# A change to a kernel

A Trainium2 kernel in raw Bass. Each change is traced through the code before it is run; then its result is given, and at the end why.

## The inputs

From the reference program:

~~~python
D_MODEL = 1024
BATCH = 1
SEQ = 512
DEPTH = 4
DEC_BATCH = 8
DEC_SEQ = 1
PAST_LEN = 4096
PAGE_SIZE = 128
N_MIXERS = 3
N_SCONV_LAYERS = (DEPTH + 2) // 3
N_RWKV_LAYERS = (DEPTH + 1) // 3
N_GLA_LAYERS = DEPTH // 3
CONV_W = 3
RMS_EPS = 1e-6
N_MOD = 6
RWKV_HEAD = 64
RWKV_HEADS = D_MODEL // RWKV_HEAD
RWKV_DECAY_LORA = 64
RWKV_A_LORA = 64
RWKV_GATE_LORA = 128
RWKV_GN_EPS = 64e-5
GLA_HEADS = 4
GLA_DK_TOTAL = D_MODEL // 2
GLA_DV_TOTAL = D_MODEL
GLA_DK = GLA_DK_TOTAL // GLA_HEADS
GLA_DV = GLA_DV_TOTAL // GLA_HEADS
GLA_GATE_RANK = 16
GLA_GATE_NORMALIZER = 16.0
GLA_CHUNK = 64
D_FF = ((8 * D_MODEL // 3 + 127) // 128) * 128
kernel_name = 'hybrid_sconv_rwkv7_gla_convffn_adaln_step'
~~~

The reference program's inputs, by name, type and shape:

~~~text
x_prompt: float32 [1, 512, 1024]
x_sample: float32 [8, 1, 1024]
state_conv_a: float32 [2, 8, 2, 1024]
state_shift_b: float32 [1, 8, 1024]
state_wkv_b: float32 [1, 8, 16, 64, 64]
state_gla_c: float32 [1, 8, 4, 128, 256]
state_conv_ffn: float32 [4, 8, 2, 2816]
c_prompt: float32 [1, 1024]
c_sample: float32 [8, 1024]
ada_w: float32 [4, 1024, 6144]
ada_b: float32 [4, 6144]
norm_g: float32 [4, 4, 1024]
sconv_w_in: float32 [2, 1024, 3072]
sconv_conv_w: float32 [2, 3, 1024]
sconv_w_out: float32 [2, 1024, 1024]
rwkv_mu: float32 [1, 6, 1024]
rwkv_w_rkv: float32 [1, 3, 1024, 1024]
rwkv_w0: float32 [1, 1024]
rwkv_w1: float32 [1, 1024, 64]
rwkv_w2: float32 [1, 64, 1024]
rwkv_a0: float32 [1, 1024]
rwkv_a1: float32 [1, 1024, 64]
rwkv_a2: float32 [1, 64, 1024]
rwkv_g1: float32 [1, 1024, 128]
rwkv_g2: float32 [1, 128, 1024]
rwkv_k_k: float32 [1, 1024]
rwkv_k_a: float32 [1, 1024]
rwkv_r_k: float32 [1, 16, 64]
rwkv_lnx_w: float32 [1, 1024]
rwkv_lnx_b: float32 [1, 1024]
rwkv_w_o: float32 [1, 1024, 1024]
gla_w_in: float32 [1, 1024, 3072]
gla_wa1: float32 [1, 1024, 16]
gla_wa2: float32 [1, 16, 512]
gla_ba: float32 [1, 512]
gla_onorm_g: float32 [1, 256]
gla_w_o: float32 [1, 1024, 1024]
ffn_w_up: float32 [4, 1024, 5632]
ffn_conv_w: float32 [4, 3, 2816]
ffn_conv_b: float32 [4, 2816]
ffn_w_down: float32 [4, 2816, 1024]
~~~

## The kernel

This version passes the check below. Parts that the changes do not touch are left out, as marked.

~~~python
import math
from contextlib import ExitStack
import concourse.bass as bass
from concourse import mybir
F32 = mybir.dt.float32
F32R = mybir.dt.float32r
ALU = mybir.AluOpType
ACT = mybir.ActivationFunctionType
AX = mybir.AxisListType
P = 128
D = 1024
TP = 512
NS = 8
T = TP + NS
HALF = T // 2
KT = D // P
DFF = 2816
FT = DFF // P
NSEQ = 1 + NS
MODT = 6 * KT
GT = 3 * KT
GW = 2 + TP + 3 * NS
CWD = GW - 2
EPS = 1e-6
HD = 64
NCH = TP // HD
RWKV_GN_EPS = 64e-5
DECAY = -math.exp(-0.5)
LEVELS = (2, 4, 8, 16, 32)
GH = 4
GDV = 256
GC = P
NGC = TP // GC
SPAN_G = (NGC - 1) * GC
G_LEVELS = (64, 32, 16, 8, 4, 2, 1)
SCW = 5 * HD
NG = 4
# ... lines 38 to 43 stand in the diff
VEC_STEP = 3
QUAD = 32
X0 = 1
DOWN_K = ((0, 8), (8, 7), (15, 7))
def ds(i, n):
    return bass.ds(i, n)
def trunk_kernel(nc, A, O, depth):
    ctx = ExitStack()
    with ctx:
        cursor = [(nc.sbuf_base + 63) // 64 * 64]
        def at(name, shape, dt, offset):
            return nc.alloc_sbuf_tensor_at(name, shape, dt, offset=offset)
        def sb(name, shape, dt=F32):
            n = 4
            for s in shape[1:]:
                n *= s
            off = cursor[0]
            cursor[0] = (off + n + 31) // 32 * 32
            return at(name, shape, dt, off)
        h = sb("h", [P, KT, T])
        u_off = cursor[0]
        u_hi = sb("u_hi", [P, KT, T], F32R)
        u_lo = sb("u_lo", [P, KT, T], F32R)
        proj = at("proj", [P, KT, T], F32, u_off)
        big_off = cursor[0]
        hid_hi = sb("hid_hi", [P, FT, T], F32R)
        hid_lo = sb("hid_lo", [P, FT, T], F32R)
        w_raw_at = cursor[0]
        w_raw = sb("w_raw", [P, 2, KT, P])
        w_hi_at = cursor[0]
        w_hi = sb("w_hi", [P, 2, KT, P], F32R)
        w_lo = sb("w_lo", [P, 2, KT, P], F32R)
        ada_raw = sb("ada_raw", [P, 2, ADA_W])
        vecs = sb("vecs", [P, 7 * P])
        mod_m = sb("mod_m", [P, GT, NSEQ])
        mod_f = sb("mod_f", [P, GT, NSEQ])
        cT = sb("cT", [P, KT, QUAD])
        acc_at = cursor[0]
        acc_sb = sb("acc_sb", [P, 2 * P])
        ident = sb("ident", [P, P])
        ones = sb("ones", [P, QUAD])
        eps_col = sb("eps_col", [P, 1])
        std_at = cursor[0]
        std = sb("std", [P, T])
        rstd = sb("rstd", [P, T])
        gate_at = cursor[0]
        gate = sb("gate", [P, 2, GW])
        conv = sb("conv", [P, 2, GW])
# ... lines 92 to 188 left out
        normed = prod
# ... lines 190 to 195 left out
        xs_rows = at("xs_rows", [NS, D], F32, big_off + 4096 + 16384)
        c_rows = at("c_rows", [NSEQ, D], F32, big_off + 8192 + 16384)
        mod_rows = at("mod_rows", [P, 2, P], F32, big_off + 28672)
        ada_pro = [at(f"ada_pro{i}", [P, KT, PRO_T * P], F32,
                      (big_off + 32768 + i * 16384) if i < 3 else u_off + (i - 3) * 16384) for i in range(5)]
        y_rows = at("y_rows", [P, 5, D], F32, big_off)
        bank = [ctx.enter_context(nc.psum_tensor(f"bank{i}", [P, 512], F32)) for i in range(8)]
        tile_ps = [(bank[0], bank[1]), (bank[2], bank[3])]
        ss_ps = (bank[4], bank[5])
        st_ps, acc_ps, ada_ps, tail_ps = bank[4], bank[6][:, 2 * P:4 * P], bank[6], bank[7]
        sums_ps = bank[4]
        rstd_ps = (bank[5][:, 0:SPAN], bank[7][:, P:P + TG])
        def sem(name):
            return ctx.enter_context(nc.semaphore(name))
        consts_ready = sem("consts_ready")
        rows_loaded = sem("rows_loaded")
        pro_turned = sem("pro_turned")
        x_copied = sem("x_copied")
        vecs_loaded = sem("vecs_loaded")
        small_copied = sem("small_copied")
        w_loaded = [sem(f"w_loaded{i}") for i in range(2)]
        hi_done = sem("hi_done")
        lo_done = sem("lo_done")
        block_done = sem("block_done")
        tile_free = [sem(f"tile_free{i}") for i in range(2)]
        ada_loaded = [sem(f"ada_loaded{i}") for i in range(2)]
        pro_mod_mm, pro_mod_copied = sem("pro_mod_mm"), sem("pro_mod_copied")
        ada_pro_loaded = [sem(f"ada_pro_loaded{i}") for i in range(GT // PRO_T)]
        ada_used = sem("ada_used")
        acc_copied, mod_mm = sem("acc_copied"), sem("mod_mm")
        mod_ready = sem("mod_ready")
        st_loaded = [sem(f"st_loaded{i}") for i in range(2)]
        st_turned = sem("st_turned")
        st_zeroed = sem("st_zeroed")
        st_placed = sem("st_placed")
        gate_ready = sem("gate_ready")
        conv_done = sem("conv_done")
        silu_done = sem("silu_done")
        hid_ready = sem("hid_ready")
        tail_copied = sem("tail_copied")
        tail_turned = sem("tail_turned")
        rows_copied = sem("rows_copied")
        rows_out = [sem(f"rows_out{i}") for i in range(2)]
        sq_done = sem("sq_done")
        sq_used = sem("sq_used")
        ss_done = sem("ss_done")
        std_done = sem("std_done")
# ... lines 243 to 248 stand in the diff
        sum_ready = sem("sum_ready")
        y_turned = sem("y_turned")
        y_left = sem("y_left")
        y_right = sem("y_right")
        outs_done = sem("outs_done")
        dve_step = sem("dve_step")
        pool_step = sem("pool_step")
        wa2_loaded, gz_mm, gz_done, ggate_done = sem("wa2_loaded"), sem("gz_mm"), sem("gz_done"), sem("ggate_done")
        gS_loaded, gargs_ready, gexp_done, gq_ready = (sem("gS_loaded"), sem("gargs_ready"), sem("gexp_done"),
                                                       sem("gq_ready"))
        gkkeys_built, g_turned, g_copied = sem("gkkeys_built"), sem("g_turned"), sem("g_copied")
        g_pool_done, gsample_ready = sem("g_pool_done"), sem("gsample_ready")
        glevel_ready, glevel_mm, glevel_put = sem("glevel_ready"), sem("glevel_mm"), sem("glevel_put")
        gkv_mm, gs_ready, gs_o_mm, gs_o_copied, gs_out = (sem("gkv_mm"), sem("gs_ready"), sem("gs_o_mm"),
                                                          sem("gs_o_copied"), sem("gs_out"))
        G_ABS, G_SOFT, G_DEC = GH, GH + 2, GH + 3
        G_LOG, G_SUM, G_TAIL = 1, 2, 3
        G_V, G_ROWS = NGC, NGC + KT + 1
        NL = len(G_LEVELS)
        G_QK, G_QD, G_KZ = 1, 2, 3
        GP_CHUNKS = NL + 2 * NGC + 1
        GSQ_ALL, GSS_ALL = 2 * NGC + 1, 2 * NGC + 1
        go_mm, go_copied, gsu_mm, gS_ready, gS_out, gsilu_done = (
            sem("go_mm"), sem("go_copied"), sem("gsu_mm"), sem("gS_ready"), sem("gS_out"), sem("gsilu_done"))
        gsq_done, gss_mm, gon_std, gon_done = sem("gsq_done"), sem("gss_mm"), sem("gon_std"), sem("gon_done")
        shift_loaded, shift_turned = sem("shift_loaded"), sem("shift_turned")
        us_ready = sem("us_ready")
        urows_copied, shift_out = sem("urows_copied"), sem("shift_out")
        mixed, xhi_done = sem("mixed"), sem("xhi_done")
        x_ready = [sem(f"x_ready{i}") for i in range(2)]
        lora_loaded, zw_done, za_done = sem("lora_loaded"), sem("zw_done"), sem("za_done")
        sig_w, sig_a = sem("sig_w"), sem("sig_a")
        ksq_done, ksum_done, knorm_done, kk_ready = (sem("ksq_done"), sem("ksum_done"), sem("knorm_done"),
                                                     sem("kk_ready"))
        prep_done, keys_ready = sem("prep_done"), sem("keys_ready")
        pads_zeroed, pad_ready = sem("pads_zeroed"), sem("pad_ready")
        srow_turned, srow_copied = sem("srow_turned"), sem("srow_copied")
        sstate_loaded, s_y_done, s_state_out = sem("sstate_loaded"), sem("s_y_done"), sem("s_state_out")
        scores_masked = sem("scores_masked")
        exp_done, bd_ready, keys_built = sem("exp_done"), sem("bd_ready"), sem("keys_built")
        sc_done, tok_done, tok_ready = sem("sc_done"), sem("tok_done"), sem("tok_ready")
        ct_ready, t1_mm, t1_ready, d_mm, mmt_ready = (sem("ct_ready"), sem("t1_mm"), sem("t1_ready"), sem("d_mm"),
                                                      sem("mmt_ready"))
        rhs_mm, rhs_ready, u_mm, uu_ready = sem("rhs_mm"), sem("rhs_ready"), sem("u_mm"), sem("uu_ready")
        y_mm, y_ready, st_mm, st_updated = sem("y_mm"), sem("y_ready"), sem("st_mm"), sem("st_updated")
        wkv_copied, wkv_out_done = sem("wkv_copied"), sem("wkv_out_done")
        g2_loaded, mean_mm, centred, csq_done, var_mm, gstd_done, ynorm_done, bonus_ready = (
# ... lines 296 to 332 left out
        count = dict(blk=0, tile=0, unit=0, ada=GT, norm=0, split=0)
# ... lines 334 to 339 left out
        def norm(kind, layer, **more):
            phase(kind, layer, 0, 0, 0, 0, 0, **more)
            count["norm"] += 1
        post = 0
        pre = 0
        for l in range(depth):
            mixer = l % 3
            norm("pre", l, mod=mod_m, group=2 * l, pre=pre, post=post, full=mixer == 1)
# ... lines 348 to 358 left out
            phase("out", l, KT // 2, 2, 2, 0, 0, pre=pre,
                  x=((hid_hi, hid_lo, hid_ready, count["unit"] - KT), (u_hi, u_lo, xy_ready, 0),
                     (go_hi, go_lo, xy_ready, KT))[mixer],
                  proj=proj if hid_x else proj_b)
            norm("post", l, mod=mod_m, sub=1, post=post, proj=proj if hid_x else proj_b)
            post += 1
            norm("pre", l, mod=mod_f, group=2 * l + 1, pre=pre, post=post, full=False)
# ... lines 366 to 368 left out
            phase("down", l, KT // 2, 6, 2, 0, 6 if l + 1 < depth else 0, proj=proj)
            norm("post", l, mod=mod_f, sub=3, post=post, proj=proj)
            post += 1
# ... lines 372 to 525 left out
        def _(pool):
# ... lines 527 to 531 left out
            pool.affine_select(out=ident[:, :], in_=ident[:, :], compare_op=ALU.not_equal, fill=1.0, base=0,
# ... lines 533 to 540 left out
            pool.wait_ge(pool_step, 6)
            n_step = [6]
            def pstep(ins):
                n_step[0] += 1
                ins.then_inc(pool_step, 1)
                pool.wait_ge(pool_step, n_step[0])
            def select(view, pattern, base, mult, op=ALU.is_ge):
                pstep(pool.affine_select(out=view, in_=view, compare_op=op, fill=0.0, base=base,
                                         pattern=pattern, channel_multiplier=mult))
            pstep(pool.memset(tile_cols[:, QUAD - 1:QUAD], 1.0))
            for hh in range(2):
                pstep(pool.memset(head_cols[hh * HD:(hh + 1) * HD, QUAD - 2 + hh:QUAD - 1 + hh], 1.0))
                pstep(pool.memset(pair_ones[hh * HD:(hh + 1) * HD, hh * HD:(hh + 1) * HD], 1.0))
            pstep(pool.memset(head_ident[:, :], 0.0))
            for hh in range(2):
                rs = slice(hh * HD, (hh + 1) * HD)
                select(sc_mask[rs, 0:HD], [[-1, HD]], 0, 1, ALU.is_gt)
                for c0 in (HD, 3 * HD):
                    select(sc_mask[rs, c0:c0 + HD], [[1, HD]], 0, -1, ALU.is_gt)
                for c0 in (2 * HD, 4 * HD):
                    select(sc_mask[rs, c0:c0 + HD], [[1, HD]], 0, -1)
                pstep(pool.affine_select(out=head_ident[rs, :], in_=head_ident[rs, :], compare_op=ALU.not_equal, fill=1.0,
                                         base=0, pattern=[[-1, HD]], channel_multiplier=1))
            for i, z in enumerate((1,) + LEVELS):
                v = up_masks[:, i, :].rearrange("p (a two z) -> p a two z", two=2, z=z)[:, :, 1, :]
                pstep(pool.memset(v, 1.0))
                select(v, [[-2 * z, P // (2 * z)], [0, z]], 0, 1)
                select(v, [[2 * z, P // (2 * z)], [0, z]], z - 1, -1)
            pstep(pool.memset(low_mask[:, :], 0.0))
            pstep(pool.memset(low_mask[:, :].rearrange("p (a two) -> p a two", two=2)[:, :, 0], 1.0))
            for hh in range(2):
                v = low_mask[hh * HD:(hh + 1) * HD, :].rearrange("p (a two) -> p a two", two=2)[:, :, 0]
                select(v, [[-2, HD // 2]], 0, 1, ALU.is_gt)
                select(v, [[2, HD // 2]], 1, -1)
            pool.sem_inc(consts_ready, 1)
            def low(n, s):
                pool.wait_ge(hi_done, n + 1)
                pool.tensor_tensor(w_lo[:, s, :, :], w_raw[:, s, :, :], w_hi[:, s, :, :].bitcast(F32),
                                   ALU.subtract).then_inc(lo_done, 1)
            def tails(q, e, ready):
                pool.wait_ge(ready, q + 1)
                pool.wait_ge(tail_turned, q + 1)
                pool.tensor_tensor(tail[:, e, 0:2], gate[:, e, TP:TP + 2], ones[:, 0:2], ALU.mult).then_inc(pool_step, 1)
                pool.tensor_tensor(tail[:, e, 2:2 + NS], gate[:, e, TP + 4:GW:3], ones[:, 0:NS], ALU.mult).then_inc(tail_copied, 1)
            low(0, 0)
            for p in plan:
                n0, q0 = p["blk"], p["unit"]
# ... lines 588 to 593 stand in the diff
                        low(n + 2, k % 2)
                        low(n + 3, (k + 1) % 2)
                        tails(q0 + 2 * it + e, e, gate_ready)
                        if ahead:
                            low(n + 4, k % 2)
                    with pool.Fori(0, p["iters"] - 1) as it:
                        conv_tile(it, 0, True)
                        conv_tile(it, 1, True)
                    conv_tile(p["iters"] - 1, 0, True)
                    conv_tile(p["iters"] - 1, 1, False)
                elif p["kind"] == "rproj":
                    def mix_low(o):
                        lo, hi = (u_lo, u_hi) if o % 2 == 0 else (xb_lo, xb_hi)
                        for k in range(0, KT, 2):
                            pool.wait_ge(xhi_done, KT * o + k + 1)
                            pool.tensor_tensor(lo[:, k, :], mix_tile(KT * o + k), hi[:, k, :].bitcast(F32),
                                               ALU.subtract).then_inc(x_ready[0], 1)
                    mix_low(0)
                    mix_low(1)
                    mix_low(2)
                    low(n0 + 2, 0)
                    mix_low(3)
                    low(n0 + 3, 1)
                    low(n0 + 4, 0)
                    for i in range(3):
                        if i < 2:
                            mix_low(4 + i)
                        iters = KT // 2 - (i == 2)
                        nb = n0 + 4 + KT * i
                        with pool.Fori(0, iters) as it:
                            for e in range(2):
                                low(nb + 2 * it + e + 1, (e + 1) % 2)
                    low(n0 + 27, 1)
                elif p["kind"] == "gproj":
                    def level_args(lvl):
                        if lvl == 0:
                            pool.wait_ge(gargs_ready, G_SUM)
                        elif 2 <= lvl < NL - 1:
                            pool.wait_ge(glevel_mm, 2 * lvl)
                        elif lvl == NL - 1:
                            pool.wait_ge(g_turned, NGC)
                        z = G_LEVELS[lvl]
                        e0, e1 = halves(g_ex[2 if lvl == NL - 1 else lvl % 2][:, :, :], z)
                        G0, G1 = halves(g_G[:, :, :], z)
                        ref = G0[:, :, :, z - 1:z].to_broadcast([P, GH, TP // (2 * z), z])
                        pool.tensor_tensor(e1, G1, ref, ALU.subtract)
                        pool.tensor_tensor(e0, ref, G0, ALU.subtract).then_inc(g_pool_done, 1)
# ... lines 641 to 715 left out
        def _(act):
# ... lines 717 to 724 left out
            act.activation(rows[:, 0, :], ident[0:2 + NS, :], ACT.Copy).then_inc(rows_out[0], 32)
            act.activation(rows[:, 1, :], ident[0:2 + NS, :], ACT.Copy).then_inc(rows_out[1], 32)
            for k in range(KT):
                act.wait_ge(pro_turned, k + 1)
                act.activation(h[:, k, 0:TP], bank[k][:, :], ACT.Copy).then_inc(x_copied, 1)
            def high(n, s):
                act.wait_ge(w_loaded[s], 16 * half_of(n) + 16)
                act.wait_ge(block_done, n + 1)
                act.activation(w_hi[:, s, :, :], w_raw[:, s, :, :], ACT.Copy).then_inc(hi_done, 1)
            def place_state(q, e):
                act.wait_ge(st_turned, q + 3)
                act.activation(gate[:, e, TP + 2:GW].rearrange("p (b r) -> p b r", r=3)[:, :, 0:2],
                               st_ps[:, 0:2 * NS].rearrange("p (b r) -> p b r", r=2), ACT.Copy)\
                   .then_inc(st_placed, 1)
            def rows_to_dram(q, qh, e, prompt, sample):
                act.wait_ge(tail_turned, q + 3)
                act.wait_ge(rows_out[e], 32 * qh + 32)
                act.activation(rows[:, e, :], tail_ps[0:2 + NS, 0:P], ACT.Copy).then_inc(rows_copied, 1)
# ... lines 743 to 759 left out
            act.wait_ge(small_copied, 3)
            statistics(0, 0)
            half_of = lambda n: 0
            high(0, 0)
            def copy_sums(group):
                act.wait_ge(ada_used, 2 + GT + KT * (group + 1))
                act.wait_ge(mod_mm, GT + KT * group)
                act.activation(acc_sb[:, :], acc_ps[:, 0:2 * P], ACT.Copy).then_inc(acc_copied, 1)
            def sums_behind(p, pair):
                if pair % (KT // 2) == KT // 2 - 1:
                    copy_sums((p["ada"] - GT) // KT + pair // (KT // 2))
            def square_last(s, n, index):
                act.wait_ge(sum_ready, index + 1)
                act.wait_ge(block_done, n + 3)
                act.activation(csb[:, 1, 0:HALF], tile_ps[s][0][:, 0:HALF], ACT.Square)
                act.activation(csb[:, 1, HALF:T], tile_ps[s][1][:, 0:HALF], ACT.Square).then_inc(last_squared, 1)
            def evacuate(t_half, s, n, dst):
                act.wait_ge(block_done, n + 3)
                act.activation(dst[:, 0:HALF], tile_ps[s][0][:, 0:HALF], ACT.Copy)
                return act.activation(dst[:, HALF:T], tile_ps[s][1][:, 0:HALF], ACT.Copy)
            for p in plan:
                l, n0, q0, t0 = p["l"], p["blk"], p["unit"], p["tile"]
                last = p["last"]
                if p["kind"] == "pre":
                    i = p["pre"]
                    if i:
                        statistics(i, KT * p["post"])
                    else:
                        half_of = lambda _n: n0 // 2
                        high(n0 + 1, 1)
                    for k in range(KT):
                        act.wait_ge(norm_done, KT * i + k + 1)
                        affine = dict(bias=p["mod"][:, k, 0:1], scale=p["mod"][:, KT + k, 0:1])
                        if p["full"]:
                            act.activation(rw_u[:, k, 0:TP], normed[:, k % 2, 0:TP], ACT.Identity, **affine)\
                               .then_inc(usb_done, 1)
                            continue
                        if k == 0 and l % 3 == 2 and p["mod"] is mod_f:
                            act.wait_ge(gs_out, 32)
                        if KT * p["split"] + k >= 2:
                            act.wait_ge(u_ready, KT * p["split"] + k - 1)
                        act.activation(u_hi[:, k, 0:TP], normed[:, k % 2, 0:TP], ACT.Identity, **affine)\
                           .then_inc(uhi_done, 1)
                        act.activation(usb[:, k % 2, 0:TP], normed[:, k % 2, 0:TP], ACT.Identity, **affine)\
                           .then_inc(usb_done, 1)
                elif p["kind"] == "post":
                    act.wait_ge(ss_done, p["post"] + 1)
                    root()
# ... lines 808 to 813 stand in the diff
                        nonlocal half_of
                        n, q, m = n0 + 6 * it + 3 * e, q0 + 2 * it + e, 2 * it + e
                        k = 3 * e
                        act.wait_ge(conv_done, q + 1)
                        act.wait_ge(tail_copied, q + 1)
                        place_state(q, e)
                        evacuate(None, k % 2, n, csb[:, e, :]).then_inc(tile_free[k % 2], 1)
                        for i in range(2, 4 + ahead):
                            half_of = lambda _n, i=i: n0 // 2 + 3 * it + (k + i) // 2
                            high(n + i, (k + i) % 2)
                            if i == 3 - e:
                                sums_behind(p, 3 * it + e)
                        if e:
                            sums_behind(p, 3 * it + 2)
                        rows_to_dram(q, q0 // 2 + it, e,
                                     O["conv_a_prompt"][j, 0, :, ds(m * P, P)],
                                     O["conv_a_sample"][j, :, 1, ds(m * P, P)])
                    for it in range(p["iters"]):
                        conv_tile(it, 0, True)
                        conv_tile(it, 1, it < p["iters"] - 1)
                elif p["kind"] == "rproj":
                    act.wait_ge(shift_turned, 2)
                    act.activation(shift_rows[:, 0:512], bank[6][0:NSEQ, :], ACT.Copy)
                    act.activation(shift_rows[:, 512:D], bank[7][0:NSEQ, :], ACT.Copy).then_inc(urows_copied, 1)
                    act.wait_ge(urows_copied, 1)
                    act.dma_start(O["shift_b_prompt"][0], shift_rows[0:1, :]).then_inc(shift_out, 16)
                    act.dma_start(O["shift_b_sample"][0], shift_rows[1:NSEQ, :]).then_inc(shift_out, 16)
                    def mix_high(o):
                        hi = u_hi if o % 2 == 0 else xb_hi
                        if o == 2:
                            act.wait_ge(block_done, n0 + 1 + 2)
                        elif o == 3:
                            act.wait_ge(block_done, n0 + 2 + 2)
                        elif o >= 4:
                            act.wait_ge(block_done, n0 + 4 + KT * (o - 4) + 2)
                        for k in range(KT):
                            act.wait_ge(mixed, KT * o + k + 1)
                            act.activation(hi[:, k, :], mix_tile(KT * o + k), ACT.Copy).then_inc(xhi_done, 1)
                    def lora_tile(n, s, dst, func, rs=slice(0, HD)):
                        act.wait_ge(block_done, n + 3)
                        act.activation(dst[:, 0:HALF], tile_ps[s][0][rs, 0:HALF], func)
                        act.activation(dst[:, HALF:T], tile_ps[s][1][rs, 0:HALF], func).then_inc(tile_free[s], 1)
                    half_of = lambda _n: n0 // 2
                    mix_high(0)
                    mix_high(1)
                    lora_tile(n0, 0, t_lora[:, 0, :], ACT.Tanh)
                    mix_high(2)
                    half_of = lambda _n: n0 // 2 + 1
                    high(n0 + 2, 0)
                    lora_tile(n0 + 1, 1, t_lora[:, 1, :], ACT.Copy)
# ... lines 864 to 889 left out
                elif p["kind"] == "gproj":
                    def gate_rank(n, s):
                        act.wait_ge(block_done, n + 3)
                        act.activation(t_ga[:, s, 0:HALF], tile_ps[s][0][0:8, 0:HALF], ACT.Copy)
                        act.activation(t_ga[:, s, HALF:T], tile_ps[s][1][0:8, 0:HALF], ACT.Copy)\
# ... lines 895 to 925 left out
                    def keys_out(c):
                        act.wait_ge(g_turned, c + 1)
                        act.activation(g_Kt[:, c, :, :], bank[5][:, :].rearrange("p (h k) -> p h k", h=GH), ACT.Copy)\
                           .then_inc(g_copied, 1)
                    def values_out(k):
                        act.wait_ge(g_turned, G_V + k + 1)
                        act.activation(g_Vt[:, :, k * P:(k + 1) * P], bank[5][:, :].rearrange("p (c v) -> p c v", c=NGC),
                                       ACT.Copy).then_inc(g_copied, 1)
                    def rows_out_of():
                        act.wait_ge(g_turned, G_ROWS)
                        act.activation(g_rows[:, :], bank[5][:, 0:3 * P], ACT.Copy)
                        act.activation(g_qkcol[:, :], bank[5][:, 3 * P:3 * P + 1], ACT.Copy).then_inc(g_copied, 1)
# ... lines 938 to 965 left out
                elif p["kind"] == "gla":
# ... lines 967 to 973 left out
                    for c in range(NGC):
                        for g in range(2):
                            act.wait_ge(go_mm, 2 * c + g + 1)
                            o = bank[g + 2 * (c % 2)][:, :]
                            act.activation(g_o[:, 4 * g:4 * g + 4, c * GC:(c + 1) * GC],
                                           o.rearrange("p (k t) -> p k t", k=4), ACT.Copy).then_inc(go_copied, 1)
# ... lines 980 to 986 left out
                    act.activation(g_so, bank[7][:, 0:GDV], ACT.Copy).then_inc(gs_o_copied, 1)
                    act.wait_ge(gs_o_mm, 2)
                    turned = bank[7][:, GDV:2 * GDV].rearrange("p (two h c) -> p h two c", two=2, h=GH)[:, :, :, 0:NS]
                    act.activation(g_o[:, :, TP:T].rearrange("p (h two) s -> p h two s", two=2), turned, ACT.Copy)\
# ... lines 991 to 996 left out
                    for k in range(KT):
                        act.wait_ge(gon_done, k + 2)
                        act.activation(go_hi[:, k, :], prod[:, k % 2, :], ACT.Copy).then_inc(yhi_done, 1)
                elif p["kind"] == "rwkv":
                    def pad_sample(j):
# ... lines 1002 to 1004 left out
                        for hh in range(2):
                            rs = slice(hh * HD, (hh + 1) * HD)
                            ins = act.activation(pad[j % 2].rearrange("p (k c) -> p k c", k=KT)[rs, :, hh:hh + P - 15:16],
                                                 src[rs, :, TP:T], ACT.Exp if src is rw_G else ACT.Copy)
                        ins.then_inc(pad_ready, 1)
                    def sample_rows_out(j):
                        act.wait_ge(srow_turned, (2, 2, 3, 6, 6, 6)[j])
                        act.activation(s_vec[:, SAMPLE_ROWS[j][0], :], bank[PAD_BANKS[j]][:, j * HD:(j + 1) * HD], ACT.Copy)\
# ... lines 1013 to 1049 left out
                    for hh in range(2):
                        rs = slice(hh * HD, (hh + 1) * HD)
                        act.activation(head_up[rs, :, :], up_masks[rs, :, rs], ACT.Copy)
# ... lines 1053 to 1057 left out
                    def tokens_out(w):
                        for i, (n, bk) in enumerate(((2, 4), (0, 1), (1, 3))):
                            act.wait_ge(tok_done, 3 * w + i + 1)
                            act.activation(tok[:, :, n * HD:(n + 1) * HD],
                                           bank[bk][:, 0:4 * HD].rearrange("p (i t) -> p i t", i=4), ACT.Copy).then_inc(tok_ready, 1)
                    def scan_step(c, q, one_more, two_more):
                        w = 2 * c + q
                        for lvl in range(len(LEVELS)):
                            for g in range(2):
                                act.wait_ge(t1_mm, 10 * w + 2 * lvl + g + 1)
                                act.activation(t1[:, 2 * g:2 * g + 2, :],
                                               bank[2 * g][:, 0:2 * HD].rearrange("p (i t) -> p i t", i=2),
                                               ACT.Copy).then_inc(t1_ready, 1)
                            if lvl == 0:
                                act.wait_ge(rhs_mm, w + 1)
                                act.activation(rhs_sb[:, :, :], bank[4][:, 0:4 * HD].rearrange("p (i t) -> p i t", i=4),
                                               ACT.Copy).then_inc(rhs_ready, 1)
                            if lvl == 1 and two_more:
                                exponents(c + 1, q)
                            if not one_more and lvl < 4:
                                for k in range(2 * lvl, 2 * lvl + 2):
                                    ins = act.activation(bonus_ones[:, k, :], pair_ones[:, :], ACT.Copy,
# ... lines 1080 to 1083 left out
                        act.activation(uu[:, :, :], bank[5][:, 0:4 * HD].rearrange("p (i t) -> p i t", i=4), ACT.Copy)\
                           .then_inc(uu_ready, 1)
                        act.wait_ge(y_mm, w + 1)
                        act.activation(rw_y[:, 4 * q:4 * q + 4, ds(HD * c, HD)],
                                       bank[6][:, 0:4 * HD].rearrange("p (i t) -> p i t", i=4), ACT.Copy)\
# ... lines 1089 to 1103 left out
                    for hh in range(2):
                        rs = slice(hh * HD, (hh + 1) * HD)
                        ins = act.activation(rw_y[rs, :, TP:T],
                                             bank[6][rs, 0:P].rearrange("p (b k a) -> p a k b", b=NS, a=2)[:, hh, :, :],
                                             ACT.Copy)
                    ins.then_inc(srow_copied, 1)
                    act.wait_ge(srow_turned, 8)
                    act.activation(wkv_out[:, :, :], bank[7][:, :].rearrange("p (i t) -> p i t", i=KT), ACT.Copy)\
# ... lines 1112 to 1120 left out
                    for k in range(KT):
                        act.wait_ge(gated, k + 1)
                        act.activation(u_hi[:, k, 0:TP], gated_sb[:, k % 2, 0:TP], ACT.Copy).then_inc(yhi_done, 1)
# ... lines 1124 to 1126 left out
                elif p["kind"] == "out":
                    act.activation(warm[:, :], eps_col[:, :], ACT.Sqrt)
                    def out_pair(it, final):
                        for e in range(2):
# ... lines 1131 to 1136 left out
                            dst = p["proj"][:, ds(2 * it + e, 1), :].rearrange("p a t -> p (a t)")
# ... lines 1138 to 1141 left out
                elif p["kind"] == "up":
                    act.activation(warm[:, :], eps_col[:, :], ACT.Silu)
                    def hidden_tile(it, e, ahead):
# ... lines 1145 to 1150 left out
                        act.activation(gate[:, e, 2:2 + HALF], tile_ps[0][0][:, 0:HALF], ACT.Copy)
                        act.activation(gate[:, e, 2 + HALF:2 + TP], tile_ps[0][1][:, 0:TP - HALF], ACT.Copy)
                        act.activation(gate[:, e, TP + 4:GW:3], tile_ps[0][1][:, TP - HALF:HALF], ACT.Copy)\
# ... lines 1154 to 1171 left out
                elif p["kind"] == "down":
                    act.activation(warm[:, :], eps_col[:, :], ACT.Sqrt)
                    def down(it, final):
                        for e in range(2):
# ... lines 1176 to 1183 left out
                            dst = p["proj"][:, ds(2 * it + e, 1), :].rearrange("p a t -> p (a t)")
# ... lines 1185 to 1191 left out
            for k in range(5):
                act.wait_ge(y_turned, 2 * k + 1)
                n = P if k < 4 else NS
                act.activation(y_rows[0:n, k, 0:512], bank[(2 * k) % 8][0:n, :], ACT.Copy).then_inc(y_left, 1)
# ... lines 1196 to 1198 left out
        def _(pe):
# ... lines 1200 to 1309 left out
            def spread_rstd(norm):
                pe.wait_ge(rstd_ready, norm + 1)
                for g in range(NG):
                    out = rstd_ps[0][:, g * TG:(g + 1) * TG] if g < NG - 1 else rstd_ps[1]
                    mm = pe.matmul(out, ident[:, g * QUAD:g * QUAD + 1].to_broadcast([P, P]), rstd[:, 0:TG],
                                   start=True, stop=True)
                mm.then_inc(rstd_turned, 1)
# ... lines 1317 to 1341 left out
            for p in plan:
                l, n0, q0, a0, t0 = p["l"], p["blk"], p["unit"], p["ada"], p["tile"]
                if p["kind"] == "pre":
                    if p["pre"]:
                        statistics(p["pre"])
                        spread_rstd(p["norm"])
                elif p["kind"] == "post":
                    pe.wait_ge(st_placed, q0 + 1)
                    pe.wait_ge(sum_ready, p["post"] + 1)
                    token_sums(csb[:, 0, :], True, False)
                    pe.wait_ge(last_squared, p["post"] + 1)
                    token_sums(csb[:, 1, :], False, True).then_inc(ss_done, 1)
                    spread_rstd(p["norm"])
                elif p["kind"] == "sconv":
                    pe.wait_ge(mod_ready, ada_group(p))
                    pe.wait_ge(std_done, p["norm"])
# ... lines 1358 to 1576 left out
                elif p["kind"] == "rwkv":
# ... lines 1578 to 1760 left out
                    def spread_sample():
                        for j in range(KT):
                            for i in range(2):
                                c = (NG - 1) * QUAD + 2 * j + i
                                mm = pe.matmul(bank[4][i * HD:(i + 1) * HD, 256 + j * NS:256 + (j + 1) * NS],
                                               ident[:, c:c + 1].to_broadcast([P, HD]), rstd[:, TP - SPAN:TG],
# ... lines 1767 to 1821 left out
                elif p["kind"] == "up":
                    pe.wait_ge(std_done, p["norm"])
# ... lines 1824 to 1867 left out
        def _(dve):
            step = [0]
            base = [0]
            def link(ins):
                step[0] += 1
                ins.then_inc(dve_step, 1)
                dve.wait_ge(dve_step, base[0] + step[0])
            def loop_steps(per, it):
                base[0] = base[0] + step[0] + per * it
                step[0] = 0
            def after_loop(b, s, per, iters):
                base[0], step[0] = b + s + per * iters, 0
# ... lines 1880 to 1911 left out
            def inverse_root(norm):
                dve.wait_ge(std_done, norm + 1)
                dve.reciprocal(rstd[:, 0:TG], std[:, 0:TG]).then_inc(rstd_ready, 1)
            def spread(norm):
                dve.wait_ge(rstd_turned, norm + 1)
                return rstd_ps[1][:, TP - SPAN:TG].unsqueeze(1).to_broadcast([P, KT, NS])
# ... lines 1918 to 1940 left out
                dve.tensor_tensor(prod[:, e, TP:T], conv[:, e, TP + 2:CWD:3], tile_ps[slot][1][:, TP - HALF:HALF],
                                  ALU.mult).then_inc(tile_free[slot], 1)
                dve.wait_ge(tile_free[slot], t_after)
            def split_hidden(e, m):
                hi = hid_hi[:, ds(m, 1), :].rearrange("p a t -> p (a t)")
                lo = hid_lo[:, ds(m, 1), :].rearrange("p a t -> p (a t)")
                link(dve.tensor_copy(hi, prod[:, e, :]))
                dve.tensor_tensor(lo, prod[:, e, :], hi.bitcast(F32), ALU.subtract).then_inc(hid_ready, 1)
            def spread_parts(slot):
                return ((slice(0, SPAN), tile_ps[slot][0][:, 0:SPAN]), (slice(SPAN, T), tile_ps[slot][1][:, 0:TG]))
            def times_rstd(out, x):
                dve.tensor_tensor(out[:, 0:SPAN], x[:, 0:SPAN], rstd_ps[0], ALU.mult)
                return dve.tensor_tensor(out[:, SPAN:TP], x[:, SPAN:TP], rstd_ps[1][:, 0:TP - SPAN], ALU.mult)
            for p in plan:
                l, n0, q0, a0, t0 = p["l"], p["blk"], p["unit"], p["ada"], p["tile"]
                if p["kind"] == "pre":
                    i, mod = p["pre"], p["mod"]
                    if i:
                        inverse_root(p["norm"])
                    rs = spread(p["norm"])
                    def normalise(k):
                        if KT * i + k >= 2:
                            dve.wait_ge(usb_done, KT * i + k - 1)
                        times_rstd(normed[:, k % 2, :], h[:, k, :]).then_inc(norm_done, 1)
                    if i:
                        dve.wait_ge(block_done, n0 + 2)
                    normalise(0)
                    link(dve.tensor_tensor(s8[:, 0], h[:, :, TP:T], rs, ALU.mult))
                    link(dve.tensor_tensor(s8[:, 0], s8[:, 0], mod[:, KT:2 * KT, 1:NSEQ], ALU.mult))
                    link(dve.tensor_tensor(s8[:, 0], s8[:, 0], mod[:, 0:KT, 1:NSEQ], ALU.add))
                    if p["full"]:
                        dve.tensor_copy(rw_u[:, :, TP:T], s8[:, 0]).then_inc(us_ready, 1)
                        for k in range(1, KT):
                            normalise(k)
                        continue
                    if l % 3 == 2 and mod is mod_f:
                        dve.wait_ge(gs_out, 32)
                        dve.wait_ge(gS_out, 16)
                    link(dve.tensor_copy(u_hi[:, :, TP:T], s8[:, 0]))
                    dve.tensor_tensor(u_lo[:, :, TP:T], s8[:, 0], u_hi[:, :, TP:T].bitcast(F32), ALU.subtract)\
                       .then_inc(us_ready, 1)
                    for k in range(KT):
                        if k + 1 < KT:
                            normalise(k + 1)
                        dve.wait_ge(usb_done, KT * i + k + 1)
                        dve.tensor_tensor(u_lo[:, k, 0:TP], usb[:, k % 2, 0:TP], u_hi[:, k, 0:TP].bitcast(F32),
                                          ALU.subtract).then_inc(u_ready, 1)
                elif p["kind"] == "post":
                    mod, proj_x = p["mod"], p["proj"]
                    inverse_root(p["norm"])
                    rs = spread(p["norm"])
# ... lines 1992 to 2003 stand in the diff
                elif p["kind"] == "sconv":
                    j = l // 3
                    b, s, PER = base[0], step[0], 2 * 3
                    with dve.Fori(0, p["iters"]) as it:
                        loop_steps(PER, it)
                        for e in range(2):
                            q, m, n, k = q0 + 2 * it + e, 2 * it + e, n0 + 6 * it + 3 * e, 3 * e
                            dve.wait_ge(tile_free[k % 2], t0 // 2 + 3 * it + k // 2 + 2)
                            dve.wait_ge(block_done, n + 4)
                            sl = (k + 1) % 2
                            dve.tensor_tensor(gate[:, e, 2:2 + HALF], csb[:, e, 0:HALF], tile_ps[sl][0][:, 0:HALF],
                                              ALU.mult)
                            dve.tensor_tensor(gate[:, e, 2 + HALF:2 + TP], csb[:, e, HALF:TP],
                                              tile_ps[sl][1][:, 0:TP - HALF], ALU.mult)
                            dve.tensor_tensor(gate[:, e, TP + 4:GW:3], csb[:, e, TP:T],
                                              tile_ps[sl][1][:, TP - HALF:HALF], ALU.mult).then_inc(gate_ready, 1)
                            dve.wait_ge(gate_ready, q + 1)
                            dve.sem_inc(tile_free[sl], 1)
                            conv3(q, e, "sconv_conv_w", j * 3 * KT, m, KT)
                            dve.wait_ge(block_done, n + 5)
                            times_tile(e, k % 2, t0 // 2 + 3 * it + (k + 2) // 2 + 2)
                            split_hidden(e, m)
                        assert step[0] == PER
                    after_loop(b, s, PER, p["iters"])
                    modulation(l, 1, mod_f)
                elif p["kind"] == "rproj":
                    dve.wait_ge(shift_turned, 1)
                    link(dve.tensor_copy(prev_s[:, :, :], bank[5][:, 0:KT * NS].rearrange("p (k s) -> p k s", k=KT)))
                    dve.wait_ge(usb_done, KT * p["pre"])
                    link(dve.tensor_tensor(rw_d[:, :, TP:T], prev_s[:, :, :], rw_u[:, :, TP:T], ALU.subtract))
                    def mix_low(m):
                        hi, lo = ((u_hi, u_lo), (xb_hi, xb_lo))[m // KT % 2]
                        dve.wait_ge(xhi_done, m + 1)
                        dve.tensor_tensor(lo[:, m % KT, :], mix_tile(m), hi[:, m % KT, :].bitcast(F32),
                                          ALU.subtract).then_inc(x_ready[1], 1)
                    for o, i in enumerate((1, 4, 5, 0, 2, 3)):
                        for k in range(KT):
                            m = KT * o + k
                            if o == 0:
                                dve.tensor_scalar(rw_d[:, k, 0:1], rw_u[:, k, 0:1], -1.0, None, ALU.mult)
                                link(dve.tensor_tensor(rw_d[:, k, 1:TP], rw_u[:, k, 0:TP - 1], rw_u[:, k, 1:TP],
                                                       ALU.subtract))
                            if o == 5:
                                dve.wait_ge(x_ready[k % 2], m // 2)
                            elif m >= 4:
                                dve.wait_ge(x_ready[k % 2], m // 2 - 1)
                            dve.scalar_tensor_tensor(mix_tile(m), rw_d[:, k, :], vec("rwkv_mu", i * KT + k),
# ... lines 2051 to 2169 left out
                elif p["kind"] == "rwkv":
# ... lines 2171 to 2202 left out
                    def sample_state(c, j):
                        vs, W = ds(KT * c, KT), s_tmp[:, :, :]
                        S = s_state[:, vs, :]
                        dve.wait_ge(dve_step, base[0] + step[0])
# ... lines 2207 to 2222 left out
                        step[0] += 1
                        ins.then_inc(dve_step, 1)
# ... lines 2225 to 2305 left out
                    b0, s0, PER = base[0], step[0], 2 * 4 + 9
                    with dve.Fori(0, NCH - 1) as c:
# ... lines 2308 to 2310 left out
                        assert step[0] == PER, step[0]
# ... lines 2312 to 2314 left out
                    dve.wait_ge(dve_step, base[0] + step[0])
# ... lines 2316 to 2346 left out
                    def shifted(k):
                        dve.wait_ge(ynorm_done, KT + k + 2)
                        step[0] += 1
                        dve.scalar_tensor_tensor(rw_y[:, k, 0:TP], rw_y[:, k, 0:TP], vec("rwkv_lnx_b", k),
                                                 rw_v[:, k, 0:TP], ALU.add, ALU.add).then_inc(dve_step, 1)
                    def gate_tile(k, behind):
                        dve.wait_ge(dve_step, base[0] + step[0] - behind)
# ... lines 2354 to 2378 left out
                elif p["kind"] == "up":
                    b, s, PER = base[0], step[0], 2 * 3
                    with dve.Fori(0, p["iters"]) as it:
# ... lines 2382 to 2390 left out
                        assert step[0] == PER
                    after_loop(b, s, PER, p["iters"])
                elif p["kind"] in ("out", "down"):
                    per = 1 if p["kind"] == "out" else 3
                    b, s, PER = base[0], step[0], 2
                    link(dve.memset(csb[:, 0, :], 0.0))
                    b, s = base[0], step[0]
                    def square(it, e):
                        dve.wait_ge(tile_free[e], t0 // 2 + it + 2)
                        o = p["proj"][:, ds(2 * it + e, 1), :].rearrange("p a t -> p (a t)")
# ... lines 2401 to 2457 left out
~~~

## The check

Each version is built for the chip and then run in the instruction-level simulator with its race detector on. The run must end, and the outputs must be finite and agree with the reference within bounds. A version can fail by a data race, a semaphore race, a deadlock, NaN or inf, wrong values, a read of memory that it has not written, or a refusal by the build. The simulator fills memory that was never written with NaN and refuses most reads of bytes that still belong to an earlier tile.

## Change 1, to the kernel above

~~~diff
--- before.py
+++ after.py
@@ -38,6 +38,7 @@
 TG = T // NG
 SPAN = 3 * TG
 PRO_T = 4
+POOL_TILES = (3, 6)
 SUM_STEP = 2
 ADA_W = KT * P
 ADA_G = GT // KT
@@ -243,6 +244,7 @@
         norm_done = sem("norm_done")
         rstd_ready, rstd_turned = sem("rstd_ready"), sem("rstd_turned")
         usb_done = sem("usb_done")
+        rows_spread, pool_scaled = sem("rows_spread"), sem("pool_scaled")
         uhi_done, last_squared = sem("uhi_done"), sem("last_squared")
         u_ready = sem("u_ready")
         h_ready = sem("h_ready")
@@ -588,6 +590,11 @@
                 last = p["last"]
                 if p["kind"] == "post" and n0 < NBLK or p["kind"] == "pre" and p["pre"] == 0:
                     low(n0 + 1, 1)
+                if p["kind"] == "post":
+                    pool.wait_ge(rows_spread, p["post"] + 1)
+                    for k in POOL_TILES:
+                        pool.tensor_tensor(p["proj"][:, k, 0:TP], p["proj"][:, k, 0:TP], normed[:, 0, 0:TP], ALU.mult)\
+                            .then_inc(pool_scaled, 1)
                 elif p["kind"] == "sconv":
                     def conv_tile(it, e, ahead):
                         n, k = n0 + 6 * it + 3 * e, 3 * e
@@ -808,6 +815,9 @@
                     if n0 < NBLK:
                         half_of = lambda _n: n0 // 2
                         high(n0 + 1, 1)
+                    act.wait_ge(rstd_turned, p["norm"] + 1)
+                    act.activation(normed[:, 0, 0:SPAN], rstd_ps[0], ACT.Copy)
+                    act.activation(normed[:, 0, SPAN:TP], rstd_ps[1][:, 0:TP - SPAN], ACT.Copy).then_inc(rows_spread, 1)
                 elif p["kind"] == "sconv":
                     j = l // 3
                     def conv_tile(it, e, ahead):
@@ -1992,12 +2002,16 @@
                     link(dve.tensor_tensor(s8[:, 0], proj_x[:, :, TP:T], rs, ALU.mult))
                     link(dve.tensor_tensor(s8[:, 0], s8[:, 0], mod[:, 2 * KT:3 * KT, 1:NSEQ], ALU.mult))
                     link(dve.tensor_tensor(h[:, :, TP:T], h[:, :, TP:T], s8[:, 0], ALU.add))
+                    dve.wait_ge(rows_spread, p["post"] + 1)
                     for k in range(KT + 1):
-                        if k < KT:
+                        own = k < KT and k not in POOL_TILES
+                        if own:
                             step[0] += 1
                             times_rstd(proj_x[:, k, :], proj_x[:, k, :]).then_inc(dve_step, 1)
                         if k:
-                            dve.wait_ge(dve_step, base[0] + step[0] - (k < KT))
+                            if k - 1 in POOL_TILES:
+                                dve.wait_ge(pool_scaled, len(POOL_TILES) * p["post"] + POOL_TILES.index(k - 1) + 1)
+                            dve.wait_ge(dve_step, base[0] + step[0] - own)
                             dve.scalar_tensor_tensor(h[:, k - 1, 0:TP], proj_x[:, k - 1, 0:TP],
                                                      mod[:, 2 * KT + k - 1, 0:1], h[:, k - 1, 0:TP], ALU.mult,
                                                      ALU.add).then_inc(h_ready, 1)
~~~

### Trace

1. The hunks, in order.
 - `POOL_TILES = (3, 6)`: two of the KT = 8 projection tiles.
 - Semaphores `rows_spread` and `pool_scaled`.
 - Pool: the chain is split. In each "post", Pool waits on `rows_spread` and scales `p["proj"][:, 3, 0:TP]` and then `[:, 6, 0:TP]` in place by `normed[:, 0, 0:TP]`.
 - ACT: in each "post", waits on `rstd_turned` and copies `rstd_ps[0]` (bank 5) and part of `rstd_ps[1]` (bank 7) into `normed[:, 0, 0:TP]`.
 - DVE: waits on `rows_spread` before its tile loop, skips `times_rstd` for tiles 3 and 6, and waits on `pool_scaled` before their h updates.

2. Shapes. T = 520, TG = 130, SPAN = 390 and TP - SPAN = 122. ACT reads bank 5 columns 0:390, then bank 7 columns 128:250. These fill `normed` columns 0:390 and 390:512, so all 512 columns that Pool reads are written. ACT may read PSUM and writes fp32 to SBUF. Pool's operands (`proj`, `proj_b`, `normed`) are all SBUF, so the ban on Pool touching PSUM is respected. All 128 partitions hold the row, because `spread_rstd` broadcasts an identity column to `[P, P]`.

3. Does the split chain lose a branch? Before, `if post.. or pre == 0: low(...)` was followed by `elif sconv`. Now the `low` test stands alone, and `if post` starts the chain that continues with sconv, rproj and gproj. The kinds are exclusive. The last post skips `low` but still scales. No branch is lost.

4. Counts. `p["post"]` runs 0, 1, ..., 7 for depth 4.
 - ACT adds one `rows_spread` per post: 1, 2, ..., 8. Pool and DVE wait for post + 1.
 - Pool adds two `pool_scaled` per post. For post 0, DVE waits for 1 (tile 3) and 2 (tile 6). For post 4 it waits for 9 and 10, and for post 7 for 15 and 16.
 - Only ACT raises the first and only Pool the second, so no different increment can meet a wait.

5. The DVE loop by hand, with step S at entry.
 - k = 0: scales tile 0, S+1.
 - k = 1: S+2, waits for S+1, updates h tile 0.
 - k = 3: `own` is False; the wait is for S+3, which covers tile 2's scaling.
 - k = 4: scales tile 4, S+4; for tile 3 waits `pool_scaled` 1 and step S+3.
 - k = 6: not own; waits S+5, covering tile 5.
 - k = 7: scales tile 7, S+6; waits `pool_scaled` 2 for tile 6.
 - k = 8: waits S+6 for tile 7.

 Every h update follows its scaling. `step` counts only what was issued, so later waits stay consistent.

6. Can the waits form a cycle? ACT does `root()`, then `high(n0 + 1, 1)`, which waits `block_done` n0+2. Since `evacuate` waits n+3 for block n, that value means block n0-1, which belongs to the previous phase. ACT then waits `rstd_turned`. PE raises it after `rstd_ready`, which DVE raises in `inverse_root` after `std_done`. That chain needs neither `rows_spread` nor `pool_scaled`. Pool's `low(n0 + 1, 1)` needs ACT's `high`, already issued ahead of the new wait. No cycle is visible.

7. Who else holds `normed[:, 0]`, that is `prod`, when ACT writes it? Earlier DVE uses precede the `rstd_ready` reciprocal on DVE's FIFO queue, and ACT follows it through PE. The gla reads of `prod` on ACT come before `root()` on ACT's own queue, and the reciprocal waits for `root()`'s `std_done`. Afterwards the next pre runs `normalise(0)`, a DVE write to the same bytes. DVE reaches it only after waiting for Pool's second product, so Pool has finished reading. The declaration of `prod` and its offset are left out, so an alias through another name cannot be tested. The pre of `mod_f` already writes `normed` before its `gs_out` wait, so that wait does not guard these bytes.

8. Pool's in-place writes to `proj`. ACT wrote the tiles in out or down and raises `rows_spread` later on the same queue. DVE's squares read `proj` before the reciprocal, so they too precede Pool through PE and ACT. DVE's `proj_x[:, :, TP:T]` read uses columns 512:520, which Pool does not touch. ACT's next `u_hi` write over `proj`'s space waits `norm_done` (`mixed` in rproj), raised by DVE after the `pool_scaled` waits. Within Pool, each core reads and writes its own partitions and the two tiles are disjoint.

9. PSUM banks. The Trainium skill's PSUM page says two engines may not access one bank and quadrant at once, reads against reads included. `dve.wait_ge(rows_spread, ...)` puts all of `times_rstd` after ACT's copies. One DVE read stands before it: `link(dve.tensor_tensor(s8[:, 0], proj_x[:, :, TP:T], rs, ALU.mult))`, with `rs` at bank 7 columns 250:258. Could it meet ACT's bank 7 copy? No semaphore separates them.

10. The two are gated by the same `rstd_turned` value. DVE's read is its first instruction there: 64 elements, about (120 + 64) / 0.96, near 190 ns by the VectorE page's PSUM cost. ACT must first copy 390 columns from bank 5, about (172 + 390) / 1.2, near 470 ns, and only then turns to bank 7. DVE was idle on the wait, while ACT may arrive later still because of `high`. The windows miss each other by some hundreds of ns. The columns are also disjoint and both accesses are reads, so no byte race exists. On a chip this is an unguarded margin; in a run it stays a possible conflict only.

11. Later PE writes to banks 5 and 7. The next pre's `statistics` body and its waits are left out. ACT's squares for it come after the new copies on ACT's queue, and DVE's h tile updates come after `rows_spread`, so anything that waits on either also follows the new reads.

12. Weighing. Counts, operands, the SBUF hand-over and the wait graph all close. The riskiest new access is ACT's bank 7 copy beside DVE's `rs` read: `times_rstd` is covered by the `rows_spread` wait, and the earlier small read is kept apart only by ACT copying `rstd_ps[0]` first. The expected result is a pass, with a bank conflict as the main alternative.

Verdict before the run: it passes the check (chance of passing: 64 in 100).

### Result

The version failed with a data race.

~~~text
PsumBankConflict: PSUM bank conflict (core 0): Activation READ(bank7) and the earlier DVE READ(bank7) both use PSUM bank 7, partitions 0-31, and nothing orders them: the earlier instruction is DVE instruction #155 and engine Activation is only synchronized with DVE instructions through #154.
Prior Instruction I-26242 : DVE TensorTensor wait:S[rstd_turned]>=2 out=[dt.float32@s8_76_set:[[64, 128], [1, 64]]] in=[dt.float32@proj_52_set+512:[[4160, 128], [520, 8], [1, 8]], dt.float32@bank7_set+250:[[512, 128], [0, 8], [1, 8]]] op=AluOpType.mult  update:S[dve_step]++1
Current Instruction I-2880 : ACT Activation out=[dt.float32@prod_72_set+390:[[1040, 128], [1, 122]]] in=[dt.float32@bank7_set+128:[[512, 128], [1, 122]], 0, 1, 0] func=ActivationFunctionType.Copy  update:S[rows_spread]++1
~~~

## Trying a fix

Steps 9 and 10 found this pair: DVE #155 reads `bank7_set+250`, Activation reads `bank7_set+128`, and the reciprocal, likely #154, is Activation's last tie to DVE. A timing margin orders nothing. Moving DVE's existing `rows_spread` wait ahead of its `rs` read supplies the order.

~~~diff
--- before.py
+++ after.py
@@ -2000,8 +2000,8 @@
                     inverse_root(p["norm"])
                     rs = spread(p["norm"])
+                    dve.wait_ge(rows_spread, p["post"] + 1)
                     link(dve.tensor_tensor(s8[:, 0], proj_x[:, :, TP:T], rs, ALU.mult))
                     link(dve.tensor_tensor(s8[:, 0], s8[:, 0], mod[:, 2 * KT:3 * KT, 1:NSEQ], ALU.mult))
                     link(dve.tensor_tensor(h[:, :, TP:T], h[:, :, TP:T], s8[:, 0], ALU.add))
-                    dve.wait_ge(rows_spread, p["post"] + 1)
                     for k in range(KT + 1):
                         own = k < KT and k not in POOL_TILES
~~~

The wait covers both ACT copies, so every DVE read of banks 5 and 7 in a post now follows them. Its count stays post + 1, and ACT needs only the reciprocal, which DVE issues earlier, so no cycle arises. The remaining risk is a fault hidden behind this one: an alias of `prod`, or a later PE write whose waits are left out. Both look covered through DVE's and ACT's queues, so a pass is likely. Chance of passing: 85 in 100.

The patched version passed the check.

The run confirms that moving the wait removes the bank conflict and that no other fault shows in the check; the patched version was not run on a chip. The patch cures the fault and gives up the overlap of DVE's small sample products with ACT's copies. "ACT needs only the reciprocal" is too narrow: `high` also waits on `w_loaded` and `block_done`. The forecast's remarks on an alias of `prod` and on a later PE write both rest on left-out lines.

## Why change 1 failed

The rule that decides the case is in the Trainium skill's PSUM page: two engines may not use one bank and quadrant at once, reads and disjoint columns included. Before the change, ACT had no such copy here, so DVE's read of `rs` had no partner.

On a chip an overlap would raise `PSUM_COLLISION` and can give wrong data. Whether the reads overlap is a matter of timing, not run.

The trace in hindsight. Step 10 went wrong, and step 12 carried it into the verdict. Step 9 had found the exact pair, asked "Could it meet ACT's bank 7 copy?" and answered "No semaphore separates them." Step 10 then set estimated durations, about 190 ns against 470 ns, in place of an order and called it "an unguarded margin".

Durations from a cost table order nothing between two engines: the check asks for a chain of waits, and the message speaks of synchronization, not of time. "The columns are also disjoint and both accesses are reads, so no byte race exists" is true of bytes but beside the point, since step 9 had just cited the bank rule that covers reads, and the result reports a bank conflict as a data race.

The printed code was enough: `spread` and the added ACT lines both wait for `rstd_turned` at norm + 1, and the `rows_spread` wait came after the `rs` read. The patched version changes only the place of that wait. The step counts in step 5 and the semaphore counts in step 4 hold on recount.

To carry over. When a change gives a second engine a read or a write of a PSUM bank, list every access that another engine makes to the same bank and quadrant, reads and disjoint columns included. Require that a chain of waits, direct or through other engines, orders each pair, and never accept an estimate of durations in its place.
